# A change to a kernel

A Trainium2 kernel in Tile for eight cores. Each change is traced through the code before it is run; then its result is given, and at the end why.

## The inputs

From the reference program:

~~~python
D_MODEL = 1024
BATCH = 1
SEQ = 512
DEPTH = 2
GRID_W = 64
CTX_LEN = 256
HEAD_DIM = 64
N_GROUPS = 4
GROUP_W = D_MODEL // N_GROUPS
A_HEADS = GROUP_W // HEAD_DIM
A_KV_HEADS = A_HEADS // 2
A_WINDOW = 128
BLK = 128
CONV_CH = GROUP_W
CONV_K = 31
C_HEADS = GROUP_W // HEAD_DIM
C_QK_DIM = HEAD_DIM // 2
C_V_DIM = HEAD_DIM
D_HEADS = GROUP_W // HEAD_DIM
NA_KH = 8
NA_KW = 16
FFN_HIDDEN = -(-8 * D_MODEL // (3 * 256)) * 256
PROJ_SIZES = (A_HEADS * HEAD_DIM, A_KV_HEADS * HEAD_DIM, A_KV_HEADS * HEAD_DIM,
              2 * CONV_CH,
              C_HEADS * 2 * C_QK_DIM, C_HEADS * 2 * C_QK_DIM, C_HEADS * C_V_DIM,
              D_HEADS * HEAD_DIM, D_HEADS * HEAD_DIM, D_HEADS * HEAD_DIM)
IN_WIDTH = sum(PROJ_SIZES)
SPLIT_IDX = tuple(int(v) for v in np.cumsum(PROJ_SIZES)[:-1])
MIX_WIDTH = A_HEADS * HEAD_DIM + CONV_CH + C_HEADS * C_V_DIM + D_HEADS * HEAD_DIM
ROPE_BASE = 10000.0
EPS = 1e-6
NEG_INF = -1e30
_drawn_inputs = setup_float32
def setup_float32(seed: int = 0) -> dict:
    key = jax.random.key(0)
    ks = jax.random.split(key, 25)
    nrm = lambda k, shape, s: jax.random.normal(k, shape, jnp.float32) * s
    D, F = D_MODEL, FFN_HIDDEN
    return {
        'x': nrm(ks[0], (BATCH, SEQ, D), 1.0),
        'c': nrm(ks[1], (BATCH, D), 1.0),
        'ctx': nrm(ks[2], (BATCH, CTX_LEN, D), 1.0),
        'c_ctx': nrm(ks[3], (D,), 1.0),
        'norm1_g': 1.0 + nrm(ks[4], (DEPTH, D), 0.1),
        'norm2_g': 1.0 + nrm(ks[5], (DEPTH, D), 0.1),
        'w_ada': nrm(ks[6], (DEPTH, D, 6 * D), 0.5 * D ** -0.5),
        'b_ada': nrm(ks[7], (DEPTH, 6 * D), 0.02),
        'w_in': nrm(ks[8], (DEPTH, D, IN_WIDTH), D ** -0.5),
        'w_out': nrm(ks[9], (DEPTH, MIX_WIDTH, D), MIX_WIDTH ** -0.5),
        'attn_sink': nrm(ks[10], (DEPTH, A_HEADS), 1.0),
        'conv_w': nrm(ks[11], (DEPTH, CONV_K, 1, CONV_CH), CONV_K ** -0.5),
        'conv_b': nrm(ks[12], (DEPTH, CONV_CH), 0.02),
        'conv_ln_g': 1.0 + nrm(ks[13], (DEPTH, CONV_CH), 0.1),
        'conv_ln_b': nrm(ks[14], (DEPTH, CONV_CH), 0.02),
        'diff_lq1': nrm(ks[15], (DEPTH, C_QK_DIM), 0.1),
        'diff_lk1': nrm(ks[16], (DEPTH, C_QK_DIM), 0.1),
        'diff_lq2': nrm(ks[17], (DEPTH, C_QK_DIM), 0.1),
        'diff_lk2': nrm(ks[18], (DEPTH, C_QK_DIM), 0.1),
        'diff_subln_g': 1.0 + nrm(ks[19], (DEPTH, C_V_DIM), 0.1),
        'na_rpb': nrm(ks[20], (DEPTH, D_HEADS, 2 * NA_KH - 1, 2 * NA_KW - 1), 0.1),
        'w_gate': nrm(ks[21], (DEPTH, D, F), D ** -0.5),
        'w_up': nrm(ks[22], (DEPTH, D, F), D ** -0.5),
        'w_down': nrm(ks[23], (DEPTH, F, D), F ** -0.5),
        'final_g': 1.0 + nrm(ks[24], (D,), 0.1),
    }
def setup_float32(seed=0):
    import zlib
    import numpy as np
    out = dict(_drawn_inputs(seed))
    spreads = {}
    factors = {'norm1_g': 2.672,
     'attn_sink': 64.0,
     'conv_b': 8.0,
     'conv_ln_g': 3.744,
     'conv_ln_b': 8.0,
     'diff_lq1': 8.0,
     'diff_lk1': 8.0,
     'diff_lq2': 8.0,
     'diff_lk2': 7.139,
     'diff_subln_g': 3.607,
     'na_rpb': 8.0}
    for name, (base, spread) in spreads.items():
        noise = np.random.default_rng([zlib.crc32(name.encode()), seed]).standard_normal(out[name].shape)
        drawn = base * np.exp(spread * noise) if base else spread * noise
        out[name] = __import__('jax').numpy.asarray(drawn.astype(out[name].dtype))
    for name, factor in factors.items():
        out[name] = (out[name] * factor).astype(out[name].dtype)
    return out
def setup_inputs():
    return {k: jnp.asarray(v).astype(jnp.bfloat16) for k, v in setup_float32(0).items()}
~~~

## The kernel

This version passes the check below. Parts that the changes do not touch are left out, as marked.

~~~python
import math
from contextlib import ExitStack
import ml_dtypes
import numpy as np
import concourse.bass as bass
from concourse import mybir
BF = mybir.dt.bfloat16
F32 = mybir.dt.float32
AF = mybir.ActivationFunctionType
ALU = mybir.AluOpType
AX = mybir.AxisListType
ALLC = ("core_a", "core_b", "hbm")
# ... lines 13 to 86 left out
def kernel(tc, ins, outs):
    nc = tc.nc
    V, A, T, G, SP = nc.vector, nc.scalar, nc.tensor, nc.gpsimd, nc.sync
    C = {k: nc.inline_tensor(v, name=f"tab_{k}") for k, v in _consts().items()}
    with ExitStack() as es:
        P = es.enter_context(tc.sbuf_pool(name="persist", bufs=1))
        W = es.enter_context(tc.sbuf_pool(name="work", bufs=2))
        PB = es.enter_context(tc.psum_pool(name="psb", bufs=3))
        PQ = es.enter_context(tc.psum_pool(name="pss", bufs=2))
        def big(name, dt=F32, n=1024):
            return PB.tile([128, n], dt, name=name, tag="big")
        def small(name, dt=F32, n=512):
            return PQ.tile([128, n], dt, name=name, tag="small")
        def mm(out, lhsT, rhs, start, stop):
            T.matmul(out, lhsT=lhsT, rhs=rhs, start=start, stop=stop)
        def gate(dma, on):
            tc.add_manual_dep(
                dma.ins, on.ins.name,
                mybir.DependencyInfo(mybir.DependencyClass.Sync, mybir.DependencyReason.DATA), reason="load after",
            )
        def run(*gens):
            for g in gens:
                for _ in g:
                    pass
# ... lines 111 to 114 left out
        rpb = W.tile([64, 2, 465], BF, name="rpb", tag="snd")
# ... lines 116 to 121 left out
        def load_x(eng, c):
            src = ins["x"][0, 256 * c : 256 * c + 256] if c < 2 else ins["ctx"][0]
            return eng.dma_start(out=xr[c][:], in_=src.rearrange("(t p) f -> p t f", p=128))
        A.dma_start(out=rows[0:8, :], in_=ins["c"].rearrange("o (k p) -> (o k) p", p=128))
        A.dma_start(out=rows[8:16, :], in_=ins["c_ctx"].rearrange("(k p) -> k p", p=128))
        SP.dma_start(out=misc[:], in_=C["misc"][:])
        load_x(SP, 0)
# ... lines 129 to 142 stand in the diff
        G.dma_start(out=brow[:], in_=ins["b_ada"].rearrange("l (k p) -> (l k) p", p=128))
        G.dma_start(out=rpb[:], in_=ins["na_rpb"].rearrange("l o r c -> l (o r c)").partition_broadcast(64))
        def load_rows():
            G.dma_start(out=rows[32:48, :], in_=ins["norm2_g"].rearrange("l (k p) -> (l k) p", p=128))
            G.dma_start(out=rows[48:56, :], in_=ins["final_g"].rearrange("(k p) -> k p", p=128))
            for nm, ap in (("cb", ins["conv_b"]), ("lg", ins["conv_ln_g"]), ("lb", ins["conv_ln_b"])):
                G.dma_start(out=rows[off[nm] : off[nm] + 4, :], in_=ap.rearrange("l (k p) -> (l k) p", p=128))
        for q, nm in enumerate(("diff_lq1", "diff_lk1", "diff_lq2", "diff_lk2")):
            G.dma_start(out=lqk[:, q, :], in_=ins[nm].rearrange("l f -> (l f)").partition_broadcast(128))
        def load_small():
            for l in range(2):
                G.dma_start(out=cw31[:, 32 * l : 32 * l + 32], in_=ins["conv_w"][l, :, 0, :])
            G.dma_start(out=sink[:], in_=ins["attn_sink"].rearrange("l o -> (l o)").partition_broadcast(128))
            for l in range(2):
                G.dma_start(out=subg[64:128, l : l + 1], in_=ins["diff_subln_g"][l].rearrange("(p o) -> p o", o=1))
        h = pid >> 1
        b = nc.s_assert_within(pid & 1, min_val=0, max_val=1)
        kv = pid >> 2
# ... lines 161 to 163 left out
        cof = 32 * pid
        vof = 64 * h
        w1 = [P.tile([128, 8, 128], BF, name=f"w1_{l}") for l in range(2)]
# ... lines 167 to 169 left out
        def load_w2(l):
            src = ins["w_in"][l].rearrange("(k p) f -> p k f", p=128)
            return [
                SP.dma_start(out=w2[l][:, :, 32 * q : 32 * q + 32], in_=src[:, :, bass.ds(o + cof, 32)])
                for q, o in enumerate((1024, 1280, 512, 768))
            ]
        def load_w1(l):
            src = ins["w_in"][l].rearrange("(k p) f -> p k f", p=128)
            SP.dma_start(out=w1[l][:, :, 0:64], in_=src[:, :, bass.ds(kad, 64)])
            SP.dma_start(out=w1[l][:, :, 64:128], in_=src[:, :, bass.ds(qad, 64)])
        def load_wv(l):
            src = ins["w_in"][l].rearrange("(k p) f -> p k f", p=128)
            SP.dma_start(out=wv[l][:, :, 0:64], in_=src[:, :, bass.ds(vad, 64)])
            SP.dma_start(out=wv[l][:, :, 64:128], in_=src[:, :, bass.ds(1536 + vof, 64)])
        def load_wo(l):
            src = ins["w_out"][l]
            wo[l] = P.tile([128, 10, 1024], BF, name=f"wo_{l}", tag="wo")
            return [
                SP.dma_start(out=wo[l][:, 8:10, :], in_=src[256:512].rearrange("(t p) f -> p t f", p=128)),
                SP.dma_start(out=wo[l][0:64, 4:8, :], in_=src[768:1024].rearrange("(t p) f -> p t f", p=64)),
                SP.dma_start(out=wo[l][0:64, 0:4, :], in_=src[0:256].rearrange("(t p) f -> p t f", p=64)),
                SP.dma_start(out=wo[l][64:128, 0:4, :], in_=src[512:768].rearrange("(t p) f -> p t f", p=64)),
            ]
        def load_gu(l):
            wg[l] = P.tile([128, 8, 352], BF, name=f"wg_{l}", tag="wg")
            wu[l] = P.tile([128, 8, 352], BF, name=f"wu_{l}", tag="wu")
            SP.dma_start(out=wg[l][:], in_=ins["w_gate"][l].rearrange("(k p) f -> p k f", p=128))
            SP.dma_start(out=wu[l][:], in_=ins["w_up"][l].rearrange("(k p) f -> p k f", p=128))
        def load_wd(l):
            wd[l] = P.tile([128, 3, 1024], BF, name=f"wd_{l}", tag="wd")
            return [
                SP.dma_start(out=wd[l][:, 0:2, :], in_=ins["w_down"][l, 0:256].rearrange("(t p) f -> p t f", p=128)),
                SP.dma_start(out=wd[l][0:96, 2, :], in_=ins["w_down"][l, 256:352]),
# ... lines 203 to 207 left out
        def load_rope(n):
            r, a, z = ((64, 1024, 2048), (128, 0, 1024))[n]
            SP.dma_start(out=rope[0:r, a:z], in_=C["rope"][bass.ds(b, 1), 0:r, a:z].rearrange("o p f -> (o p) f"))
        def load_core():
            SP.dma_start(out=core[:], in_=C["core"][bass.ds(pid, 1)].rearrange("o p f -> (o p) f"))
        def load_addc():
            SP.dma_start(
                out=addc[:].rearrange("p a b c -> p (a b c)"),
                in_=C["addc"][bass.ds(b, 1)].rearrange("o p f -> (o p) f"),
            )
        def load_own():
            for c in range(3):
                src = ins["x"][0, 256 * c : 256 * c + 256] if c < 2 else ins["ctx"][0]
                SP.dma_start(out=xin[32 * c : 32 * c + 32, :], in_=src[bass.ds(cof, 32), :])
# ... lines 222 to 244 left out
        A.preload_act_table_set("natural_log_exp_and_others")
        warm = small("warm")
        for _ in range(20):
            mm(warm[:, 0:128], ones_d[:], ones_d[:], True, True)
        def spin(ps, n):
            for _ in range(n):
                mm(ps[:, 0:448], ones_d[:], misc[:, 0:448], True, True)
# ... lines 252 to 265 left out
        def rsqrt(out, in_, scale=1.0):
            p0, n = in_.start_partition(), in_.shape[0]
            A.activation(out, in_, AF.Ln, bias=epsc[p0 : p0 + n, :], scale=scale)
            A.activation(out, out, AF.Exp, scale=-0.5)
        def sigmoid(out, in_):
            p0, n = in_.start_partition(), in_.shape[0]
            q0, m = out.start_partition(), out.shape[0]
            A.activation(out, in_, AF.Relu, bias=limc[p0 : p0 + n, :])
            A.activation(out, out, AF.Exp, scale=-1.0, bias=limc[q0 : q0 + m, :])
            A.activation(out, out, AF.Ln, bias=1.0)
            A.activation(out, out, AF.Exp, scale=-1.0)
# ... lines 277 to 283 left out
        def send(key, dst, src, **kw):
            inc = cc.remote_dma_broadcast_einops(dst, src, remote_sem=sems[key], **kw)
            cc.wait_inc(sems[key], inc, acquire=[dst])
        vec = P.tile([128, 68], F32, name="vec")
        pv0 = small("pv0", BF, 1024)
# ... lines 289 to 291 left out
        scv = P.tile([128, 8, 2], BF, name="scv")
        e1 = W.tile([128, 16], F32, name="e1", bufs=1)
        mods = [P.tile([128, 48, 2], F32, name=f"mods{l}") for l in range(2)]
        gains = [P.tile([128, 2, 8, 2], F32, name=f"gains{l}") for l in range(2)]
        bada = P.tile([128, 2, 48], F32, name="bada")
        def ada(l, q, wt, copy=A.copy):
            pm = small(f"pm{l}{q}")
# ... lines 299 to 306 stand in the diff
            return done
        def ada_finish(l, q):
            a, z = ((0, 16), (16, 48))[q]
            V.tensor_tensor(
                mods[l][:, a:z, :], mr[l][q][:].rearrange("p r (j s) -> p (r j) s", s=2),
                bada[:, l, a:z].unsqueeze(2).to_broadcast([128, z - a, 2]), ALU.add,
            )
            V.scalar_tensor_tensor(
                gains[l][:, q], mods[l][:, 24 * q + 8 : 24 * q + 16, :], 1.0,
                vcol(("n1", "n2")[q], 8 * l).unsqueeze(2).to_broadcast([128, 8, 2]), ALU.add, ALU.mult,
            )
# ... lines 318 to 320 left out
        def square(c, t, act):
            o = ssq[:, 2 * c + t : 2 * c + t + 1]
            junk = W.tile([128, 1024], BF, name="junka" if act else "junkv", tag="t2k", bufs=3)
            if act:
                A.activation(junk[:], xr[c][:, t, :], AF.Square, accum_out=o)
# ... lines 326 to 341 left out
        def xpose(c, dg):
            out = []
            for n, a in ((4, 0), (2, 4), (2, 6)) if c == 1 else ((4, 0), (4, 4)):
                ps = (small if n == 2 else big)(f"px{c}{a}")
                for k in range(n):
                    for t in range(2):
                        for hl in range(2):
                            o = 256 * k + 128 * t
                            f = 128 * (a + k)
                            mm(ps[:, o : o + 128], xr[c][:, t, f : f + 128], dg[:, t, hl, :], hl == 0, hl == 1)
                out += [ps[:, 256 * k : 256 * k + 256] for k in range(n)]
            return out
        def modulate0(c, px, eng):
            s = int(c == 2)
            for k in range(4) if eng is V else range(4, 8):
                g, m = gains[0][:, 0, k, s : s + 1], mods[0][:, k, s : s + 1]
                if eng is A:
                    A.activation(H0[c][:, k, :], px[k], AF.Identity, bias=m, scale=g)
# ... lines 360 to 362 left out
        brep = W.tile([64, PITCH], BF, name="brep", tag="snd")
# ... lines 364 to 368 left out
        def bias_rows():
            for l in range(2):
                src = rpb[:, l, :]
                rev = bass.AP(src.tensor, src.offset + 464, [list(src.ap[0]), [-1, 465]])
                for w, ap in ((0, rev), (1, src)):
                    A.mul(brep[:, 48 + 465 * (2 * l + w) : 513 + 465 * (2 * l + w)], ap, colc[0:64, 1:2])
                yield
        def bias_write():
            SP.dma_start(out=bscr[:], in_=brep[:])
        def bias_read(l):
            for w in (1, 0):
                e_tab[l][w] = P.tile([128, 14, 64], BF, name=f"e{l}_{w}", tag=f"e{w}")
                for pb in range(2):
                    o = 48 + 465 * (2 * l + w) + 31 * (1 - pb) + 15
                    base = bscr[:]
                    SP.dma_start(
                        out=e_tab[l][w][64 * pb : 64 * pb + 64],
                        in_=bass.AP(base.tensor, base.offset + o, [[PITCH - 1, 64], [31, 14], [1, 64]]),
# ... lines 387 to 395 left out
        def scalars():
# ... lines 397 to 402 left out
            yield
            sm = W.tile([128, 2, 2], F32, name="lsum", bufs=1)
            V.tensor_reduce(sm[:], pr[:], axis=AX.X, op=ALU.add)
            A.activation(sm[:], sm[:], AF.Exp)
# ... lines 407 to 412 left out
            yield
        def conv_diag(l):
# ... lines 415 to 419 left out
            yield
            pw = small(f"pcw{l}")
            mm(pw[:, 0:8], wr[:], tapg[0:31], True, True)
            cwt = W.tile([128, 8], BF, name="cwt")
            A.copy(cwt[:], pw[:, 0:8])
# ... lines 425 to 428 left out
            yield
        xT = P.tile([128, 8, 96], F32, name="xT")
        def own_tokens():
            px = small("pxo", BF, 1024)
            pxv = px[:, 0:768].rearrange("p (k t) -> p k t", k=8)
            for k in range(8):
                T.transpose(pxv[:, k, :], xin[:, 128 * k : 128 * k + 128], ident[0:96, 0:96])
            V.tensor_copy(xT[:], pxv)
        def strm(c):
            return int(c == 2)
        def norm_stats(cols):
# ... lines 440 to 442 left out
            pm = small("pnorm")
            for q in range(2):
                A.activation(sq[:, 4 * q : 4 * q + 4, 0:n], xT[:, 4 * q : 4 * q + 4, a:z], AF.Square)
                for k in range(4 * q, 4 * q + 4):
                    mm(pm[:, 0:n], ones_d[:], sq[:, k, 0:n], k == 0, k == 7)
            r = W.tile([128, 96], F32, name="rn")
            rsqrt(r[:, 0:n], pm[:, 0:n])
# ... lines 450 to 454 left out
        def norm_gather(l, n, chunks, dsts, keys):
            cols = (32 * chunks[0], 32 * chunks[-1] + 32)
            xgs = [gained(gains[l][:, n, :, strm(c) : strm(c) + 1], c) for c in chunks]
            r = norm_stats(cols)
            for i, c in enumerate(chunks):
                s = strm(c)
                hs = W.tile([128, 8, 32], BF, name="hs")
                V.tensor_tensor(xgs[i][:], xgs[i][:], r[:, 32 * i : 32 * i + 32].unsqueeze(1).to_broadcast([128, 8, 32]), ALU.mult)
                V.tensor_tensor(hs[:], xgs[i][:], mods[l][:, 24 * n : 24 * n + 8, s : s + 1].to_broadcast([128, 8, 32]), ALU.add)
                send(keys[i], dsts[i][:].rearrange("p k (r t) -> p k r t", r=8), hs[:], repeat="R p k t -> S p k R t")
        def fold(ap, nch):
            if len(ap.shape) == 2:
                return ap[:, 0 : 256 * nch].rearrange("p (c s t) -> p c s t", s=8, t=32)
            return ap.rearrange("p s (c t) -> p c s t", t=32)
        def proj(w, c, H, name):
            ps = small(name)
            for k in range(8):
                mm(ps[:, 0:256], w[:, k, :], H[:, k, :], k == 0, k == 7)
            return ps
        def proj_c(l, c, H, st):
            s = slice(256 * c, 256 * c + 256)
            ps = (big if l == 0 and c == 0 else small)(f"p2{c}")
            for k in range(8):
                mm(ps[:, 0:256], w2[l][:, k, :], H[:, k, :], k == 0, k == 7)
            if "raw2" not in st:
                st["raw2"] = W.tile([128, 768], BF, name="raw2", tag="t15", bufs=7)
            raw2 = st["raw2"]
            A.copy(raw2[:, s], ps[:, 0:256])
            yield
            if c < 2:
                mm(ps[0:64, 256:512], perm2[0:64, :], raw2[0:64, s], True, True)
# ... lines 486 to 495 left out
            yield
        def glu(st, a, z):
            if "ge" not in st:
                st["ge"] = W.tile([128, 768], F32, name="ge", tag="rd", bufs=1)
            sigmoid(st["ge"][64:96, a:z], st["raw2"][96:128, a:z])
        def glu_out(nch, st):
            ge, raw2 = st["ge"], st["raw2"]
            G.tensor_tensor(rep0[0:32, 15:527], ge[64:96, 0:512], raw2[64:96, 0:512], ALU.mult)
            if nch == 3:
                G.tensor_tensor(rep0[0:32, 559:815], ge[64:96, 512:768], raw2[64:96, 512:768], ALU.mult)
        def proj_a(l, c, H, st):
            s = slice(256 * c, 256 * c + 256)
            ps = proj(w1[l], c, H, f"p1{c}")
            if c < 2:
                raw1 = W.tile([128, 256], BF, name="raw1")
                A.copy(raw1[:], ps[:, 0:256])
                yield
                mm(ps[:, 256:512], perm1, raw1[:], True, True)
                ta1 = W.tile([128, 256], F32, name="ta1", tag="t1k", bufs=8)
                tb1 = W.tile([128, 256], F32, name="tb1", tag="t1k", bufs=8)
                V.tensor_tensor(ta1[:], ps[:, 0:256], rope[:, 256 * c : 256 * c + 256], ALU.mult)
# ... lines 517 to 519 left out
            else:
                A.copy(KA[0:64, s], ps[0:64, 0:256])
                if l == 0:
                    A.mul(QA[0:64, s], ps[64:128, 0:256], 0.125)
            yield
        def proj_v(l, c, H):
            ps = small(f"pv{c}")
            for t in range(2):
                for k in range(8):
                    mm(ps[:, 128 * t : 128 * t + 128], H[:, k, 128 * t : 128 * t + 128], wv[l][:, k, :], k == 0, k == 7)
            pvw = ps[:, 0:256].rearrange("p (t w f) -> p t w f", t=2, w=2)
            A.copy(VA[:, 2 * c : 2 * c + 2, 0:64], pvw[:, :, 0, :])
            A.mul(VC[:, 2 * c : 2 * c + 2, 64:128], pvw[:, :, 1, :], coef[:, l : l + 1])
        def conv_rep(l, q_ctx):
            n = 828 if q_ctx else 540
            px = big("px")
            for j in range(4):
                mm(px[32 * j : 32 * j + 32, 0:512], ident[0:32, 0:32], rep0[0:32, j : j + 512], True, True)
                mm(px[32 * j : 32 * j + 32, 512:n], ident[0:32, 0:32], rep0[0:32, 512 + j : n + j], True, True)
            A.copy(rep[:, 0:n], px[:, 0:n])
        def conv_out(l, q_ctx, nch):
            cs = W.tile([128, 8, 32 * nch], BF, name=f"cs{l}", tag="t15", bufs=7)
            for i, (a, n) in enumerate(((0, 512), (544, 256)) if q_ctx else ((0, 512),)):
                pc = small("pc")
                for g in range(8):
                    mm(pc[:, 0:n], diag[l][:, g, :], rep[:, a + 4 * g : a + 4 * g + n], g == 0, g == 7)
                V.tensor_copy(fold(cs[:], nch)[:, 2 * i : 2 * i + n // 256], pc[:, 0:n].rearrange("p (c s t) -> p c s t", s=8, t=32))
                yield
            send(f"cr{l}", cr[l][:], cs[:], rearrange="R p S f -> S p R f")
            yield
        def conv_norm(l, nt, st):
            pcv = small("pcv")
            for ct in range(2):
                for r in range(4):
                    mm(pcv[:, nt * ct : nt * ct + nt], ident, cr[l][:, 4 * ct + r, :], r == 0, r == 3)
            cx = W.tile([128, 2, nt], BF, name=f"cx{l}", bufs=1, tag="cx")
            for ct in range(2):
                V.tensor_scalar(cx[:, ct, :], pcv[:, nt * ct : nt * ct + nt], vcol("cb", 2 * l + ct, 1), None, op0=ALU.add)
            yield
            pmu = small("pmu")
            for ct in range(2):
                mm(pmu[:, 0:nt], ones_c[:], cx[:, ct, :], ct == 0, ct == 1)
            cd = W.tile([128, 2, nt], F32, name=f"cd{l}", bufs=1, tag="cd")
            V.tensor_tensor(cd[:], cx[:], pmu[:, 0:nt].unsqueeze(1).to_broadcast([128, 2, nt]), ALU.subtract)
            csq = W.tile([128, 2, nt], BF, name=f"csq{l}", bufs=1, tag="csq")
            A.activation(csq[:], cd[:], AF.Square)
            yield
            pvr = small("pvr")
            for ct in range(2):
                mm(pvr[:, 0:nt], ones_c[:], csq[:, ct, :], ct == 0, ct == 1)
            rr = W.tile([128, nt], F32, name=f"rr{l}", bufs=1, tag="rr")
            rsqrt(rr[:], pvr[:, 0:nt])
            V.tensor_tensor(cd[:], cd[:], rr[:].unsqueeze(1).to_broadcast([128, 2, nt]), ALU.mult)
            for ct in range(2):
                V.tensor_scalar(
                    cd[:, ct, :], cd[:, ct, :], vcol("lg", 2 * l + ct, 1), vcol("lb", 2 * l + ct, 1), op0=ALU.mult, op1=ALU.add
                )
            ce = W.tile([128, 2, nt], F32, name=f"ce{l}", bufs=1, tag="ce")
            sigmoid(ce[:], cd[:])
            yc = W.tile([128, 2, nt], BF, name=f"yc{l}", bufs=1, tag="yc")
            V.tensor_tensor(yc[:], cd[:], ce[:], ALU.mult)
            st["yc"] = yc
            yield
        KQ = ((KA, QA, 64), (KC, QC, 32))
        def att_max(l, which, q_ctx, st):
# ... lines 585 to 587 left out
            for t in range(4):
                ps = big("s")
                q = Q[:, 128 * t : 128 * t + 128]
                mm(ps[:, 0:512], q, K[:, 0:512], True, which == 1)
                if which == 0:
                    mm(ps[:, 0:512].rearrange("p (a f) -> p a f", a=8), ident, e_tab[l][1][:, 6 - 2 * t : 14 - 2 * t, :], False, True)
                mm(ps[:, 512:768], q, K[:, 512:768], True, True)
# ... lines 595 to 616 left out
            st["aug", which] = (V.tensor_copy if which == 0 else A.copy)(Q[d : d + w, 0 : 128 * nq], pt[d : d + w, 0 : 128 * nq])
            yield
        def att_exp(l, which, q_ctx, st):
            K, Q, d = KQ[which]
            if "PT" not in st:
                st["PT"] = [P.tile([128, 2, 2, 512], BF, name=f"PT{l}{q}", tag=f"r{q}") for q in range(3)]
            PT = st["PT"]
            for kp in range(3):
                ps = big("st")
                for u in range(2):
                    kt = 2 * kp + u
                    o = ps[:, 512 * u : 512 * u + 512]
                    bias = which == 0 and kt < 4
                    mm(o, K[:, 128 * kt : 128 * kt + 128], Q[:, 0:512], True, not bias)
                    if bias:
                        mm(o.rearrange("p (a f) -> p a f", a=8), ident, e_tab[l][0][:, 6 - 2 * kt : 14 - 2 * kt, :], False, True)
                A.activation(PT[kp][:, which].rearrange("p a f -> p (a f)"), ps[:], AF.Exp)
                yield
            PTc = None
            if q_ctx:
                PTc = W.tile([128, 2, 256], BF, name="PTc")
                ps = big("stc")
                for u in range(2):
                    mm(ps[:, 256 * u : 256 * u + 256], K[:, 512 + 128 * u : 640 + 128 * u], Q[:, 512:768], True, True)
                A.activation(PTc[:].rearrange("p a f -> p (a f)"), ps[:, 0:512], AF.Exp)
            st["P", which] = (PT, PTc)
            yield
        def att_pv(l, which, q_ctx, ys, st):
            PT = st["PT"]
            Vt = (VA, VC)[which]
            nch = 3 if q_ctx else 2
            n = 256 * nch
            po = big("po")
            for kt in range(6):
                mm(po[:, 0:512], Vt[:, kt, :], PT[kt // 2][:, which, kt % 2, :], kt == 0, which == 1 and kt == 5)
            if which == 1:
                yield
            PTc = st["P", which][1]
            if which == 0:
                mm(po[:, 0:512], selrow[64:66, :], QA[64:66, 0:512], False, True)
            if q_ctx:
                for u in range(2):
                    mm(po[:, 512:768], Vt[:, 4 + u, :], PTc[:, u, :], u == 0, which == 1 and u == 1)
                if which == 0:
                    mm(po[:, 512:768], selrow[64:66, :], QA[64:66, 512:768], False, True)
            yield
            o, d = (0, 64) if which == 0 else (64, 0)
            rd = W.tile([128, 768], F32, name="rd", tag="rd", bufs=1)
            A.activation(rd[o : o + 64, 0:n], po[d : d + 64, 0:n], AF.Ln)
            A.activation(rd[o : o + 64, 0:n], rd[o : o + 64, 0:n], AF.Exp, scale=-1.0)
            out = fold(ys[o : o + 64], nch)
            num, den = fold(po[o : o + 64], nch), fold(rd[o : o + 64], nch)
            V.tensor_tensor(out, num, den, ALU.mult)
            yield
        def subln(l, nt):
            yp = yr[l][:].rearrange("p (q u) f -> p q u f", u=2)
            oc = W.tile([128, 4, nt], F32, name=f"oc{l}", tag="t15", bufs=7)
            V.tensor_tensor(oc[64:128], yp[64:128, :, 0, :], yp[64:128, :, 1, :], ALU.add)
            oq = W.tile([128, 4, nt], BF, name=f"oq{l}", bufs=1, tag="oq")
            V.tensor_tensor(oq[64:128], oc[64:128], oc[64:128], ALU.mult)
            yield
            pn = small("pn")
            mm(pn[64:128, 0 : 4 * nt], ones_h[64:128, :], oq[64:128].rearrange("p a f -> p (a f)"), True, True)
            rh = W.tile([128, 4 * nt], F32, name=f"rh{l}", tag="t15", bufs=7)
            rsqrt(rh[64:128, :], pn[64:128, 0 : 4 * nt])
            V.scalar_tensor_tensor(
                yp[64:128, :, 0, :], oc[64:128], sg[64:128, l : l + 1],
                rh[64:128, :].rearrange("p (a f) -> p a f", a=4), ALU.mult, ALU.mult,
            )
            yield
        def out_proj(l, nt, st):
            nch = nt // 32
            pw, yc = big("pw"), st["yc"]
            g0 = 16
            for hf in range(2):
                mm(pw[:, 512 * hf : 512 * hf + 4 * nt], zeros[:], misc[:, 0 : 4 * nt], True, False)
            def part(m, ts):
                o = 512 * (m // 4) + nt * (m % 4)
                for t in ts:
                    kk = 64 if 4 <= t < 8 else 128
                    rhs = yc[:, t - 8, :] if t >= 8 else yr[l][0:kk, 2 * (t - 4) + 1, :] if t >= 4 else yr[l][:, 2 * t, :]
                    mm(pw[:, o : o + nt], wo[l][0:kk, t, 128 * m : 128 * m + 128], rhs, False, t == 9 and m % 4 == 3)
            for hf in range(2):
                for ts in ((4, 5, 6, 7), (0, 1, 2, 3), (8, 9)):
                    for m in range(4 * hf, 4 * hf + 4):
                        part(m, ts)
                pv4 = pw[:, 512 * hf : 512 * hf + 4 * nt].rearrange("p (m t) -> p m t", t=nt)
                tmp = W.tile([128, 4, 96], F32, name="rtmp", tag="t15", bufs=7)
                for a, z, s in [(0, 64, 0)] + ([(64, 96, 1)] if nt > 64 else []):
                    V.tensor_tensor(
                        tmp[:, :, a:z], pv4[:, :, a:z],
                        mods[l][:, g0 + 4 * hf : g0 + 4 * hf + 4, s : s + 1].to_broadcast([128, 4, z - a]), ALU.mult,
                    )
                xs = xT[:, 4 * hf : 4 * hf + 4, 0:nt]
                o = V.tensor_tensor(xs, xs, tmp[:, :, 0:nt], ALU.add)
                st.setdefault("res", o)
        def mixer_proj(l, c, H, st):
            if c == 0:
# ... lines 715 to 722 stand in the diff
            nt = 32 * nch
            if l:
                run(proj_c(l, 2, H[2], st))
            mc = att_max(l, 1, q_ctx, st)
            next(mc)
            next(mc)
            next(mc)
            if l == 0:
# ... lines 731 to 738 stand in the diff
            ma, ec, gc, ga = att_max(l, 0, q_ctx, st), att_exp(l, 1, q_ctx, st), att_aug(l, 1, q_ctx, st), att_aug(l, 0, q_ctx, st)
            next(gc)
            next(ma)
# ... lines 742 to 748 stand in the diff
            next(ma)
# ... lines 750 to 756 stand in the diff
            pv = att_pv(l, 1, q_ctx, ys, st)
            next(ea)
            proj_v(l, 2, H[2])
            next(ea)
            next(pv)
            next(pv)
            next(pv)
            next(ea)
# ... lines 765 to 789 stand in the diff
        def gate_up(l, c, H, own, wait=0):
            hT = W.tile([128, 3, 256], BF, name="hT", tag="t15", bufs=7)
            pg = big("pg")
            pu = small("pu")
            spin(pg, wait)
            for j, w in ((0, wg[l]), (1, wu[l])):
                for t in range(2):
                    for k in range(8):
                        o = 512 * j + 256 * t
                        mm(pg[:, o : o + 256], w[:, k, 128 * t : 128 * t + 128], H[:, k, :], k == 0, k == 7)
            for j, w in ((0, wg[l]), (1, wu[l])):
                for k in range(8):
                    mm(pu[0:96, 256 * j : 256 * j + 256], w[:, k, 256:352], H[:, k, :], k == 0, k == 7)
            yield
            first = None
            for ps, m, n, dst in ((pg, 128, 512, hT[:, 0:2, :].rearrange("p a f -> p (a f)")), (pu, 96, 256, hT[0:96, 2, :])):
                sgm = W.tile([128, 512], F32, name="sgm", tag="t2k", bufs=3)
                sigmoid(sgm[0:m, 0:n], ps[0:m, 0:n])
                o = V.tensor_tensor(sgm[0:m, 0:n], sgm[0:m, 0:n], ps[0:m, 0:n], ALU.mult)
                first = first or o
                V.tensor_tensor(dst, sgm[0:m, 0:n], ps[0:m, n : 2 * n], ALU.mult)
            own["first"] = own.get("first") or first
            own[c] = hT
            yield
        def down(l, c, hT):
            snd = W.tile([128, 8, 8, 32], BF, name="snd", tag="snd")
            for q in range(2):
                ps = big("dn")
                for m in range(4 * q, 4 * q + 4):
                    for t in range(3):
# ... lines 820 to 830 stand in the diff
            pa = small("pa")
            for r in range(8):
                mm(pa[:, 0:256], ident, rcv[l][c][:, r].rearrange("p m t -> p (m t)"), r == 0, r == 7)
            s = strm(c)
            tmp = W.tile([128, 8, 32], F32, name="ctmp", tag="t1k", bufs=8)
            V.tensor_tensor(
                tmp[:], pa[:, 0:256].rearrange("p (m t) -> p m t", m=8),
                mods[l][:, 40:48, s : s + 1].to_broadcast([128, 8, 32]), ALU.mult,
            )
            xs = xT[:, :, 32 * c : 32 * c + 32]
            return V.tensor_tensor(xs, xs, tmp[:], ALU.add)
# ... lines 842 to 846 left out
        G.tensor_tensor(
            scv[:].rearrange("p k s -> p s k"), e1[:].rearrange("p (s k) -> p s k", s=2),
            vec[:, 0:16].rearrange("p (s k) -> p s k", s=2), ALU.mult,
        )
        sent = ada(0, 0, wada0)
# ... lines 852 to 855 left out
        gate(load_x(SP, 2), sent)
# ... lines 857 to 862 left out
        pv1 = small("pv1", BF, 1024)
# ... lines 864 to 871 left out
        br = bias_rows()
        rnorm(1)
        next(br)
        next(br)
        dg = diags(1, V)
# ... lines 877 to 883 stand in the diff
        modulate0(0, px0, A)
        square(2, 0, True)
        square(2, 1, False)
        modulate0(1, px1, A)
        modulate0(1, px1, V)
        st0 = {}
        c0 = proj_c(0, 0, H0[0], st0)
        next(c0)
        rnorm(2)
        run(scal)
        dg = diags(2, V)
        a0 = proj_a(0, 0, H0[0], st0)
        next(a0)
        run(br)
        bias_write()
        bias_read(0)
# ... lines 900 to 905 stand in the diff
        next(c0)
        c1 = proj_c(0, 1, H0[1], st0)
        next(c1)
        next(a0)
        px2 = xpose(2, dg)
        next(c1)
        modulate0(2, px2, V)
        modulate0(2, px2, A)
        a1 = proj_a(0, 1, H0[1], st0)
# ... lines 915 to 917 left out
        pv2 = small("pv2", BF, 1024)
        T.transpose(pv2[:, 0:68], rows[0:68, :], ident[0:68, 0:68])
        A.copy(vec[:, 32:68], pv2[:, 32:68])
        c2 = proj_c(0, 2, H0[2], st0)
        next(c2)
        next(c2)
        st0["cd"] = conv_diag(0)
        next(st0["cd"])
        bias_add(0)
        glu(st0, 0, 512)
        mixer_send(0, H0, st0)
        bias_read(1)
        run(conv_diag(1))
        cmA.__exit__(None, None, None)
        H2 = [[P.tile([128, 8, 256], BF, name=f"H2_{l}{c}", tag=f"r{3 * l + c}") for c in range(3 - l)] for l in range(2)]
        rcv = [[P.tile([128, 8, 8, 32], BF, name=f"rcv{l}{c}", tag=f"r{5 + 3 * l + c}") for c in range(3 - l)] for l in range(2)]
        H1 = [P.tile([128, 8, 256], BF, name=f"H1_{c}", tag=f"r{10 + c}") for c in range(3)]
        names = ["mr10", "mr11", "cr1", "yc1", "ya1"]
        names += [f"h2{l}{c}" for l in range(2) for c in range(3 - l)]
        names += [f"d{l}{c}" for l in range(2) for c in range(3 - l)] + [f"h1{c}" for c in range(3)]
        cmB = tc.collective(
            replica_groups=GROUPS, sems=len(names),
            shared_outs=[mr[1][0][:], mr[1][1][:], cr[1][:], yr[1][:]] + [t[:] for t in H2[0] + H2[1] + rcv[0] + rcv[1] + H1],
# ... lines 941 to 961 stand in the diff
        next(gu)
        load_gu(1)
        down(0, 1, own[1])
        norm_gather(1, 0, [0], [H1[0]], ["h10"])
        down(0, 2, own[2])
        collect(0, 1)
# ... lines 968 to 980 stand in the diff
        run(gate_up(1, 0, H2[1][0], own, 9))
        run(gate_up(1, 1, H2[1][1], own))
        down(1, 0, own[0])
        down(1, 1, own[1])
        cmB.__exit__(None, None, None)
        og = P.tile([64, 8, 1024], BF, name="og", tag="wo")
        with tc.collective(replica_groups=GROUPS, sems=2, shared_outs=[og[:]], stream="out") as co:
            for c in range(2):
                collect(1, c)
# ... lines 990 to 993 left out
                pf = small("pf", BF, 1024)
                for k in range(8):
                    T.transpose(pf[0:32, 128 * k : 128 * k + 128], xf[:, k, :], ident)
                of = W.tile([64, 1024], BF, name="of", tag="t2k", bufs=3)
                o = slice(32 * c, 32 * c + 32)
                V.tensor_copy(of[o, :], pf[0:32, :])
                inc = co.remote_dma_broadcast_einops(og[o], of[o], remote_sem=co.sems[c], repeat="R p f -> S p R f")
                co.wait_inc(co.sems[c], inc, acquire=[og[o]])
                SP.dma_start(
# ... lines 1003 to 1005 left out
~~~

## The check

Each version is built for the chip and then run in the instruction-level simulator with its race detector on. The run must end, and the outputs must be finite and agree with the reference within bounds. A version can fail by a data race, a semaphore race, a deadlock, NaN or inf, wrong values, a read of memory that it has not written, or a refusal by the build. The simulator fills memory that was never written with NaN and refuses most reads of bytes that still belong to an earlier tile. Tile gives a tile its slot at its first write; tiles of one tag take their slots in the order in which the code first writes them, while other ready work may be reordered; a deadlock over slots is found when the kernel is built. The race detector takes semaphore waits and drains, with what follows from them, as order. Queue order serves between TensorE's matmuls and transposes, except in the row-tile case below; on another engine it does not order a compute instruction's write after an earlier compute instruction's read, whatever the distance. It also counts as data races, when nothing orders them, two engines on one PSUM bank and 32-partition quadrant, reads included; two matmuls from different row tiles of one tiling mode into one bank and quadrant; and two Pool instructions in which different Q7 cores both read or both write the same 16 partitions, the cores being counted from each operand's start partition. A wait on an engine's compute instruction covers its earlier compute instructions. Most reads of SBUF or PSUM bytes last written under another tensor's name are refused, padding included.

## Change 1, to the kernel above

~~~diff
--- before.py
+++ after.py
@@ -129,14 +129,15 @@
         pid = SP.partition_id()
         pid = SP.snap(pid, min_val=0, max_val=7)
         def load_ada(l):
-            t = P.tile([128, 8, 768], BF, name=f"wada{l}", tag="wada")
+            tags = ("wa", "wb", "wc") if l == 0 else ("r10", "r11", "r12")
+            ts = [P.tile([128, 8, 256], BF, name=f"wada{l}{q}", tag=tags[q]) for q in range(3)]
+            load_ada2(l, ts, 0)
+            return ts
+        def load_ada2(l, ts, q):
             src = ins["w_ada"][l].rearrange("(k p) f -> p k f", p=128)
-            d = SP.dma_start(out=t[:, :, 0:256], in_=src[:, :, bass.ds(256 * pid, 256)])
-            return t, d
-        def load_ada2(l, t):
-            src = ins["w_ada"][l].rearrange("(k p) f -> p k f", p=128)
-            return SP.dma_start(out=t[:, :, 256:768], in_=src[:, :, bass.ds(2048 + 512 * pid, 512)])
-        wada0, _ = load_ada(0)
+            o = 256 * pid if q == 0 else 2048 + 256 * (q - 1) + 512 * pid
+            SP.dma_start(out=ts[q][:], in_=src[:, :, bass.ds(o, 256)])
+        wada0 = load_ada(0)
         load_x(SP, 1)
         off = dict(c=0, cc=8, n1=16, n2=32, fg=48, cb=56, lg=60, lb=64)
         G.dma_start(out=rows[16:32, :], in_=ins["norm1_g"].rearrange("l (k p) -> (l k) p", p=128))
@@ -299,8 +300,8 @@
             j0, n = 2 * q, 2 + 2 * q
             for j in range(n):
                 for k in range(8):
-                    o = 128 * (j0 + j)
-                    mm(pm[:, 2 * j : 2 * j + 2], wt[:, k, o : o + 128], scv[:, k, :], k == 0, k == 7)
+                    o = 128 * ((j0 + j) % 2)
+                    mm(pm[:, 2 * j : 2 * j + 2], wt[(j0 + j) // 2][:, k, o : o + 128], scv[:, k, :], k == 0, k == 7)
             ms = W.tile([128, 8], F32, name="ms")
             done = copy(ms[:, 0 : 2 * n], pm[:, 0 : 2 * n])
             send(f"mr{l}{q}", mr[l][q][:], ms[:, 0 : 2 * n], repeat="R p f -> S p R f")
@@ -715,8 +716,13 @@
                 G.memset(QC[32:33, :], 0.0)
                 G.memset(QA[64:66, :], 0.0)
             gc, ga = proj_c(l, c, H[c], st), proj_a(l, c, H[c], st)
-            next(gc), next(ga), next(gc), next(ga)
+            next(gc), next(ga)
+            yield
+            next(gc), next(ga)
+            yield
+            glu(st, 256 * c, 256 * c + 256)
             proj_v(l, c, H[c])
+            yield
         def mixer_send(l, H, st):
             q_ctx = l == 0
             nch = 3 if q_ctx else 2
@@ -731,8 +737,9 @@
                 proj_v(l, 1, H[1])
             next(mc)
             next(mc)
-            glu(st, 512 if l == 0 else 0, 256 * nch)
-            glu_out(nch, st)
+            if l == 0:
+                glu(st, 512, 768)
+                glu_out(nch, st)
             run(proj_a(l, 2, H[2], st))
             if l == 0:
                 next(st["cd"])
@@ -742,7 +749,8 @@
             next(ma)
             next(gc)
             next(ma)
-            conv_rep(l, q_ctx)
+            if l == 0:
+                conv_rep(l, q_ctx)
             next(ec)
             next(ma)
             next(ec)
@@ -750,7 +758,8 @@
             next(ga)
             next(ec)
             next(ec)
-            co, ea = conv_out(l, q_ctx, nch), att_exp(l, 0, q_ctx, st)
+            cn, sn = conv_norm(l, nt, st), subln(l, nt)
+            co, ea = conv_out(l, q_ctx, nch) if l == 0 else cn, att_exp(l, 0, q_ctx, st)
             next(ga)
             next(co)
             ys = W.tile([128, 8, nt], BF, name=f"ys{l}", tag="t15", bufs=7)
@@ -765,25 +774,21 @@
             run(co)
             send(f"yc{l}", yr[l][64:128], ys[64:128], rearrange="R p S f -> S p R f")
             run(ea)
-            cn, sn = conv_norm(l, nt, st), subln(l, nt)
             pv = att_pv(l, 0, q_ctx, ys, st)
             next(pv)
             next(sn)
-            next(cn)
-            spin(small("spin"), 2)
-            next(cn)
             if l == 0:
-                ada(0, 1, wada0, V.tensor_copy)
-            else:
-                spin(small("spin"), 2)
+                next(cn)
             next(pv)
             send(f"ya{l}", yr[l][0:64], ys[0:64], rearrange="R p S f -> S p R f")
+            if l == 0:
+                next(cn)
+                ada(0, 1, wada0, V.tensor_copy)
             next(sn)
-            next(cn)
             if l == 0:
-                own_tokens()
-                ada_finish(0, 1)
-            spin(small("spin"), 7)
+                next(cn)
+            if l:
+                spin(small("spin"), 7)
             return st
         def mixer_finish(l, st):
             out_proj(l, 96 if l == 0 else 64, st)
@@ -820,11 +825,9 @@
                         kk = 128 if t < 2 else 96
                         o = 256 * (m % 4)
                         mm(ps[:, o : o + 256], wd[l][0:kk, t, 128 * m : 128 * m + 128], hT[0:kk, t, :], t == 0, t == 2)
-                f = V.tensor_copy if q == 0 else A.copy
-                f(
-                    snd[:, :, 4 * q : 4 * q + 4, :].rearrange("p s m t -> p m s t"),
-                    ps[:].rearrange("p (m s t) -> p m s t", m=4, s=8),
-                )
+                pv4 = ps[:].rearrange("p (m s t) -> p m s t", m=4, s=8)
+                for f, a in ((V.tensor_copy, 0), (A.copy, 2)):
+                    f(snd[:, :, 4 * q + a : 4 * q + a + 2, :].rearrange("p s m t -> p m s t"), pv4[:, a : a + 2])
             dst = rcv[l][c]
             send(f"d{l}{c}", dst[:].rearrange("p r m t -> p r (m t)"), snd[:].rearrange("p s m t -> p s (m t)"), rearrange="R p S f -> S p R f")
         def collect(l, c):
@@ -877,7 +880,8 @@
         px1 = xpose(1, dg)
         scal = scalars()
         next(scal)
-        load_ada2(0, wada0)
+        load_ada2(0, wada0, 1)
+        load_ada2(0, wada0, 2)
         load_own()
         ada_finish(0, 0)
         modulate0(0, px0, V)
@@ -900,6 +904,9 @@
         load_wo(0)
         load_gu(0)
         load_wd(0)
+        wada1 = load_ada(1)
+        load_ada2(1, wada1, 1)
+        load_ada2(1, wada1, 2)
         load_w2(1)
         load_w1(1)
         load_wv(1)
@@ -941,21 +948,21 @@
         )
         cc = cmB.__enter__()
         sems = dict(zip(names, cc.sems))
+        ada(1, 0, wada1, V.tensor_copy)
+        ada(1, 1, wada1, V.tensor_copy)
+        own_tokens()
+        ada_finish(0, 1)
+        spin(small("spin"), 5)
         mixer_finish(0, st0)
+        ada_finish(1, 0)
+        ada_finish(1, 1)
         norm_gather(0, 1, [0, 1, 2], H2[0], ["h200", "h201", "h202"])
         own = {}
-        wada1, d = load_ada(1)
-        gate(d, st0["res"])
-        load_ada2(1, wada1)
-        ada(1, 0, wada1)
-        ada(1, 1, wada1)
-        run(gate_up(0, 0, H2[0][0], own))
+        run(gate_up(0, 0, H2[0][0], own, 9))
         for d in load_wo(1):
             gate(d, own["first"])
         run(gate_up(0, 1, H2[0][1], own))
         down(0, 0, own[0])
-        ada_finish(1, 0)
-        ada_finish(1, 1)
         gu = gate_up(0, 2, H2[0][2], own)
         next(gu)
         collect(0, 0)
@@ -968,13 +975,19 @@
         norm_gather(1, 0, [1], [H1[1]], ["h11"])
         bias_add(1)
         st1 = {}
-        mixer_proj(1, 0, H1, st1)
-        last = collect(0, 2)
+        mp = mixer_proj(1, 0, H1, st1)
+        next(mp)
+        collect(0, 2)
+        next(mp)
+        norm_gather(1, 0, [2], [H1[2]], ["h12"])
+        next(mp)
+        run(mixer_proj(1, 1, H1, st1))
+        glu_out(2, st1)
+        conv_rep(1, False)
+        run(conv_out(1, False, 2))
+        mixer_send(1, H1, st1)
         for d in load_wd(1):
-            gate(d, last)
-        norm_gather(1, 0, [2], [H1[2]], ["h12"])
-        mixer_proj(1, 1, H1, st1)
-        mixer_send(1, H1, st1)
+            gate(d, st1["aug", 1])
         mixer_finish(1, st1)
         norm_gather(1, 1, [0, 1], H2[1], ["h210", "h211"])
         own = {}
~~~

### Trace

1. The hunks, in order.
 - load_ada: one [128,8,768] tile under tag "wada" becomes three [128,8,256] tiles, tags wa/wb/wc (layer 0) and r10/r11/r12 (layer 1).
 - ada: index into the list of tiles.
 - mixer_proj: becomes a generator with three yields, and gains a glu per chunk.
 - mixer_send: glu, glu_out and conv_rep run only for l == 0; for l == 1 `co` is conv_norm; spins and the order of cn, ada and own_tokens change.
 - down: each copy to snd is split between VectorE and ScalarE.
 - load_ada2 calls: two for layer 0; wada1 is loaded early, before load_w2(1).
 - After cmB enters: ada(1,·), own_tokens and ada_finish are placed there.
 - Layer 1: collect(0,2) and norm_gather(1,0,[2]) sit between steps of mixer_proj(1,0); the conv runs before mixer_send; load_wd(1) is gated on st["aug",1].

2. Indices of ada. q=0: j0+j is 0,1, so ts[0], o = 0,128. q=1: 2,3 give ts[1], o = 0,128; 4,5 give ts[2]. The sources are 256*pid, 2048+512*pid and 2304+512*pid. The old columns 256:768 came from 2048+512*pid, so column 512 came from 2304+512*pid. The largest end is 2304+3584+256 = 6144, the width of w_ada. Values agree.

3. Space: three 4096-byte tiles replace 12288 bytes; the r tags already hold 4096-byte H1 tiles. No growth.

4. Can H1 land on wada1 while ada(1) still reads it? H1_0 to H1_2 carry r10 to r12 and are shared_outs of cmB, entered before `ada(1, 0, wada1, V.tensor_copy)`. The matmuls of ada need only wada1, scv and a PSUM slot. So they can run and release the slots whether H1 takes its slot at entry or later. A peer's H1 send needs rcv from this core's down(0,·), whose matmuls follow ada(1,1) on TensorE, and mr10. The Trainium skill's TensorE page says matmuls complete in program order. That closes it.

5. down: for q and a, `snd[:, :, 4*q+a : 4*q+a+2, :]` covers m = 0-1 (V), 2-3 (A), 4-5, 6-7. Each ps spans 1024 fp32, two banks; m 0-1 take columns 0:512 and m 2-3 take 512:1024. The PSUM page counts two engines on one bank and quadrant as a collision; here V reads the first bank and A the second. All of snd is written before the send. Clean.

6. mixer_send for l == 0: cn is stepped three times, and conv_norm has three yields, the last after `st["yc"] = yc`. run(co) sends cr0 before the first. ada(0,1) sends mr01 before cmA exits, and ada_finish(0,1) reads it before mixer_finish uses mods[0]. own_tokens writes xT before out_proj reads it. For l == 1, run(co) finishes conv_norm, so yc is set; cr1 was sent by run(conv_out(1, False, 2)). Closed.

7. glu for layer 1: glu(st,0,256) and glu(st,256,512) write ge[64:96, 0:512] after raw2 is written by the first next(gc). glu_out(2) reads exactly 0:512. ge holds tag rd, bufs=1; the next rd is in att_pv, after glu_out. conv_rep(1,False) reads rep0 up to column 543, where 527:559 is the untouched gap. Closed.

8. PSUM slots in the new interleaving. `PQ = ... bufs=2`, and every small has the one tag "small". Step 1 of mp:
 - `next(gc)`: ps = small("p20"), matmuls, `A.copy(raw2[:, s], ...)`, yield. Slot 1 is held.
 - `next(ga)`: ps = small("p10"), `A.copy(raw1...)`, yield. Slot 2 is held.
 Then mixer_proj yields and the caller runs collect(0,2): `pa = small("pa")`, a third tile. Before the change this collect stood after the whole mixer_proj, with p20 and p10 finished. Can a slot come free for pa?

9. p10 is freed only after the part behind its yield: `mm(ps[:, 256:512], perm1, raw1[:], True, True)`, then `V.tensor_tensor(ta1[:], ps[:, 0:256], rope...)`. That code is written after collect(0,2). ta1 is `tag="t1k", bufs=8`, and so is collect's tmp: `name="ctmp", tag="t1k", bufs=8`. Tiles of one tag get their first writes in code order, so ta1 must come after ctmp. ctmp's first write reads pa: `V.tensor_tensor(tmp[:], pa[:, 0:256]...)`. Hence p10's release waits for ta1, ta1 for ctmp, ctmp for pa, and pa for a slot. Eight buffers in t1k do not help, since the obstacle is order.

10. The other exit is p20. Its remaining work is `mm(ps[0:64, 256:512], perm2..., raw2...)` with c = 0 < 2, then lines 486 to 495, which are left out. They must combine ps[0:64,0:256] with ps[0:64,256:512] through rope, as proj_a does with ta1 and tb1. If their temporaries are t1k tiles, p20 is caught in the same cycle. The tag is not printed. In the printed passing code of layer 0, no third small is taken between a proj_c or proj_a and its second half: proj_c(0,0) is put in big, and only c1 and a0 hold smalls together.

11. The remaining places: norm_gather(1,0,[2]) comes after the second yield, with both projections finished; pnorm finds a slot. The third step needs only one small for proj_v. load_wd(1) gated on st["aug",1], an instruction set in mixer_send(1), is issued after that. gate_up's spin of 9 writes pg[:,0:448] before the real start=True matmuls, on one engine.

12. Weighing: every value and address traced agrees. The one place that does not close is collect(0,2) between the halves of both projections: a third "small" on two slots, with the t1k order tying the release of p10 surely, and of p20 probably, to pa itself. If it holds, the build finds a slot deadlock before anything runs. The forecast is that deadlock, with the unprinted tag in proj_c as the remaining doubt.

Verdict before the run: it deadlocks (chance of passing: 35 in 100).

### Result

The version deadlocked.

~~~text
concourse.bass_interp.DeadlockException: Deadlock detected!
Tile pa_1689 (needed by I-1690, InstMatmult from kernel.py::101) is waiting for a slot of tag 'small' of pool 'pss' (bufs=2); all of that tag's slots are held by p10_1678, p20_1667.
If the tiles on a line above must be live at the same time, raise bufs= for their tag or give some of them another tag.
Core 0, ins I-1691, InstMatmult from kernel.py::101 deadlocked waiting for instruction I-1690, InstMatmult from kernel.py::101 to start in instruction I-1691
Core 0, ins I-1692, InstMatmult from kernel.py::101 deadlocked waiting for instruction I-1691, InstMatmult from kernel.py::101 to start in instruction I-1692
Core 0, ins I-1699, InstTensorTensor from kernel.py::839 deadlocked waiting for instruction I-1697, InstMatmult from kernel.py::101 to complete in instruction I-1699
Core 0, ins I-1700, InstTensorTensor from kernel.py::844 deadlocked waiting for instruction I-1699, InstTensorTensor from kernel.py::839 to complete in instruction I-1700
Core 0, ins I-1701, InstMatmult from kernel.py::101 deadlocked waiting for instruction I-1697, InstMatmult 
~~~

## Trying a fix

Steps 8 to 10 found this: pa_1689, the tile of collect(0, 2), waits for tag 'small' (bufs=2), held by p10_1678 and p20_1667; I-1699 likely writes ctmp. The message is cut. A repair must give pa a slot that neither projection holds; 'big' offers one and keeps the interleaving.

~~~diff
--- before.py
+++ after.py
@@ -832,5 +832,5 @@
             send(f"d{l}{c}", dst[:].rearrange("p r m t -> p r (m t)"), snd[:].rearrange("p s m t -> p s (m t)"), rearrange="R p S f -> S p R f")
         def collect(l, c):
-            pa = small("pa")
+            pa = (big if l == 0 and c == 2 else small)("pa")
             for r in range(8):
                 mm(pa[:, 0:256], ident, rcv[l][c][:, r].rearrange("p m t -> p (m t)"), r == 0, r == 7)
~~~

No 'big' tile is open between the first and second steps of mp: both dn tiles of down(0, 2) are freed by their copies. So pa gets a slot, ctmp is written, then ta1, and p10 and p20 can finish. PSUM stays at 3 * 2 + 2 = 8 banks. The other collects keep their small slot. The remaining risk is a fault in the later layer 1 order, which the build had not reached. Chance of passing: 80 in 100.

The patched version passed the check.

The run confirms that taking `pa` of `collect(0, 2)` out of 'small' ends the deadlock, and that the later layer 1 order passes; the patched version was not run on a chip. The patch cures the fault and keeps the interleaving. It gives up one of the three 'big' slots while `pa` lives. That `pa` finds that slot free was read partly past `bias_add`, whose body is left out. The run does not prove the t1k link.

## Why change 1 failed

A slot frees only after its holder's last access, and the check states that tiles of one tag get their first writes in code order. Before the change `collect(0, 2)` stood after the whole `mixer_proj(1, 0, H1, st1)`, so no third small was asked for between the halves. The order of `ta1` after `ctmp` remains likely, since the message does not name it; what holds `p20` is in left-out lines.

On a chip. The build stops while the instructions are being ordered, so no program exists and nothing reaches a chip.

The trace in hindsight. The forecast of a deadlock was right, by the true cause. Steps 8 and 9 decided it: a third "small" on two slots, and, likely, `ctmp` before `ta1` in tag "t1k". The result settles the open doubt of step 10: `p20` was held too, though the lines that hold it are left out. The patched version then passed with only `pa` moved, so the later order that steps 6, 7 and 11 traced passed as well.

Step 10's clause "only c1 and a0 hold smalls together" speaks of layer 0 and holds for its printed lines, but it leaves layer 1 out. In the kernel before the change, `mixer_proj` began `next(gc), next(ga)`, which for layer 1, chunk 0 opened `p20` and `p10` together as well. That pair was safe in `small` until `collect` was put between the halves.

To carry over. When a helper becomes a generator and other work is placed at its yields, count the tiles of each tag still open at each yield, and check whether the inserted work takes another of that tag or an earlier place in a tag that the suspended code needs to finish.
